# A change to a kernel

A Trainium2 kernel in Tile. Each change is traced through the code before it is run; then its result is given, and at the end why.

## The inputs

From the reference program:

~~~python
D_MODEL = 1024
BATCH = 1
SEQ = 1024
DEPTH = 1
N_MEM = 256
EPS = 1e-6
MLSTM_HEADS = 4
MLSTM_HEAD_DIM = D_MODEL // 4
MLSTM_WIDTH = MLSTM_HEADS * MLSTM_HEAD_DIM
QKV_BLOCK = 4
CONV_WIDTH = 4
CHUNK = 64
ATTN_HEADS = 8
ATTN_HEAD_DIM = D_MODEL // 16
ATTN_WIDTH = ATTN_HEADS * ATTN_HEAD_DIM
ROPE_DIM = ATTN_HEAD_DIM // 4
ROPE_THETA = 500000.0
DILATED_PATTERNS = ((128, 1), (512, 4), (2048, 16))
BAND_BLOCK = 128
XATTN_HEADS = 4
XATTN_HEAD_DIM = D_MODEL // 8
XATTN_WIDTH = XATTN_HEADS * XATTN_HEAD_DIM
MIX_WIDTH = MLSTM_WIDTH + ATTN_WIDTH + XATTN_WIDTH
IN_SIZES = [MLSTM_WIDTH] * 3 + [ATTN_WIDTH] * 4 + [XATTN_WIDTH] * 2
IN_WIDTH = sum(IN_SIZES)
IN_OFFSETS = [int(o) for o in np.cumsum(IN_SIZES)[:-1]]
kernel_name = "hymba_mlstm_dilated_memory_block"
_first_inputs = setup_inputs
_narrow_inputs = setup_inputs
~~~

The reference program's inputs, by name, type and shape:

~~~text
x: float32 [1, 1024, 1024]
mem: float32 [1, 256, 1024]
g_norm: float32 [1, 1024]
w_in: float32 [1, 1024, 6144]
conv_w: float32 [1, 4, 1024]
conv_b: float32 [1, 1024]
w_q_blk: float32 [1, 256, 4, 4]
w_k_blk: float32 [1, 256, 4, 4]
w_v_blk: float32 [1, 256, 4, 4]
w_gate: float32 [1, 3072, 8]
b_gate: float32 [1, 8]
g_head: float32 [1, 1024]
skip: float32 [1, 1024]
g_mem: float32 [1, 1024]
w_mem_kv: float32 [1, 1024, 1024]
w_out: float32 [1, 2048, 1024]
g_final: float32 [1024]
~~~

## The kernel

This version passes the check below.

~~~python
from contextlib import ExitStack
import numpy as np
import concourse.bass as bass
import concourse.tile as tile
from concourse import mybir
from concourse._compat import with_exitstack
F32 = mybir.dt.float32
F32R = mybir.dt.float32r
I32 = mybir.dt.int32
AF = mybir.ActivationFunctionType
ALU = mybir.AluOpType
AX = mybir.AxisListType
P = 128
T = 1024
FILL_AT = [[1, 0, 0, 0], [1, 0, 0, 0], [1, 0, 0, 0], [1, 1, 0, 0]]
FILL_GATE = 2
FILL_HEAD = (1, 2)
KC = 8
EPS = 1e-6
ADD, SUB, MUL, MAX, MIN = ALU.add, ALU.subtract, ALU.mult, ALU.max, ALU.min
@with_exitstack
def hymba_kernel(ctx: ExitStack, tc: tile.TileContext, x, mem, chv, w_all, w_out,
                 wbd, wgt, bgt, g_fin, c_mask, c_cos, c_sin, c_id, c_tri, c_bd,
                 out, dbg=None):
    nc = tc.nc
    V, S, G, PE = nc.vector, nc.scalar, nc.gpsimd, nc.tensor
    base = ctx.enter_context(tc.tile_pool(name="base", bufs=1))
    ps = ctx.enter_context(tc.tile_pool(name="ps", bufs=1, space=bass.MemoryType.PSUM))
    dr = ctx.enter_context(tc.tile_pool(name="dr", bufs=1, space=bass.MemoryType.DRAM))
    def dump(name, ap):
        if dbg is not None and name in dbg:
            nc.sync.dma_start(dbg[name], ap)
    uid = [0]
    def nm(s):
        uid[0] += 1
        return f"{s}_{uid[0]}"
    def pj():
        return ps.tile([P, 512], F32, name=nm("pj"), tag="pj", bufs=2)
    def s1():
        return ps.tile([P, 512], F32, name=nm("s1"), tag="s1", bufs=3)
    def tp():
        return ps.tile([P, 512], F32, name=nm("tp"), tag="tp", bufs=2)
    def po():
        return ps.tile([P, 512], F32, name=nm("po"), tag="po", bufs=1)
    def g4(dt=F32, n=1024):
        return base.tile([P, n], dt, name=nm("g"), tag="g", bufs=NG)
    NG = 14
    def t2k(dt=F32):
        return base.tile([P, 512], dt, name=nm("t2k"), tag="t2k", bufs=6)
    def x4(shape, dt=F32):
        return base.tile(shape, dt, name=nm("x4"), tag="x4", bufs=3)
    def tagged(tag, shape, dt=F32, bufs=1):
        return base.tile(shape, dt, name=nm(tag), tag=tag, bufs=bufs)
    def split(hi, lo, src, eng_lo=None):
        S.activation(hi, src, AF.Copy)
        (eng_lo or V).tensor_tensor(lo, src, hi.bitcast(F32), op=SUB)
    def newton_rsqrt(pool, r, v, shape, tag):
        a = pool.tile(shape, F32, name=nm(tag), tag=tag + "a", bufs=2)
        V.tensor_scalar(r.bitcast(I32), v.bitcast(I32), -0.5, float(0x5F3759DF), op0=MUL, op1=ADD)
        for _ in range(3):
            V.tensor_tensor(a, r, r, op=MUL)
            V.scalar_tensor_tensor(a, a, -0.5, v, op0=MUL, op1=MUL)
            V.scalar_tensor_tensor(r, a, 1.5, r, op0=ADD, op1=MUL)
    ident = base.tile([P, P], F32, name="ident")
    chv_s = base.tile([P, KC, 9], F32, name="chv_s")
    nc.sync.dma_start(ident, c_id)
    nc.sync.dma_start(chv_s, chv)
    G_NORM, G_MEM, CW, CB, G_HEAD, SKIP = 0, 1, 2, 6, 7, 8
    hch = base.tile([P, KC, 7], F32, name="hch")
    V.tensor_scalar(hch, chv_s[:, :, 2:9], 0.5, None, op0=MUL)
    def col(i, j):
        return chv_s[:, j, i:i + 1]
    def hcol(i, j):
        return hch[:, j, i - 2:i - 1]
    def wload(src):
        raw = base.tile([P, 1024], F32, name=nm("wr"), tag="wr", bufs=2)
        nc.sync.dma_start(raw, src)
        hi = base.tile([P, 1024], F32R, name=nm("wh"), tag="wh", bufs=2)
        lo = base.tile([P, 1024], F32R, name=nm("wl"), tag="wl", bufs=2)
        split(hi, lo, raw)
        return hi, lo
    def proj_ch(w, ah, al, c0, n, o):
        hi, lo = w
        cs = slice(c0, c0 + n)
        for k in range(KC):
            ks = slice(k * P, (k + 1) * P)
            PE.matmul(o, hi[:, ks], ah(k, cs), start=k == 0, stop=False)
            PE.matmul(o, hi[:, ks], al(k, cs), start=False, stop=False)
            PE.matmul(o, lo[:, ks], ah(k, cs), start=False, stop=k == KC - 1)
    def proj_t(ws, ah, al, tt, o):
        cs = slice(tt * P, (tt + 1) * P)
        nk = 4 * len(ws)
        for k in range(nk):
            hi, lo = ws[k // 4]
            ks = slice((k % 4) * 256, (k % 4) * 256 + 256)
            PE.matmul(o, ah(k, cs), hi[:, ks], start=k == 0, stop=False)
            PE.matmul(o, ah(k, cs), lo[:, ks], start=False, stop=False)
            PE.matmul(o, al(k, cs), hi[:, ks], start=False, stop=k == nk - 1)
    def h8(dt):
        return base.tile([P, 2, T], dt, name=nm("h8"), tag="hn", bufs=8)
    hnh2 = [h8(F32R) for _ in range(4)]
    hnl2 = [h8(F32R) for _ in range(4)]
    hnh = [hnh2[k // 2][:, k % 2, :] for k in range(KC)]
    hnl = [hnl2[k // 2][:, k % 2, :] for k in range(KC)]
    def hn_h(k, cs):
        return hnh[k][:, cs]
    def hn_l(k, cs):
        return hnl[k][:, cs]
    pa = pm = pk = base
    def load_norm(src, r0, n):
        tiles = []
        for i in range(n):
            xt = g4()
            nc.sync.dma_start(xt, src[(r0 + i) * P:(r0 + i + 1) * P, :])
            ss = base.tile([P, 1], F32, name=nm("ss"), tag="ss", bufs=4)
            rs = base.tile([P, 1], F32, name=nm("rs"), tag="rs", bufs=4)
            junk = pa.tile([P, T], F32, name=nm("junk"), tag="P7", bufs=1)
            S.activation(junk, xt, AF.Square, accum_out=ss)
            V.tensor_scalar(ss, ss, 1.0 / 1024, EPS, op0=MUL, op1=ADD)
            newton_rsqrt(base, rs, ss, [P, 1], "nr")
            V.tensor_scalar(xt, xt, rs, None, op0=MUL)
            tiles.append(xt)
        return tiles
    def xpose_norm(tiles, k, o, scale, oh, ol):
        for i, xt in enumerate(tiles):
            PE.transpose(o[:, i * P:(i + 1) * P], xt[:, k * P:(k + 1) * P], ident)
        n = len(tiles) * P
        S.activation(oh, o[:, :n], AF.Copy, scale=scale)
        V.scalar_tensor_tensor(ol, o[:, :n], scale, oh.bitcast(F32), op0=MUL, op1=SUB)
    def stp(k):
        return (pj, s1, tp, s1, tp, s1)[k % 6]()
    for half in range(2):
        xts = load_norm(x, 4 * half, 4)
        for k in range(KC):
            hs = slice(half * 512, half * 512 + 512)
            xpose_norm(xts, k, stp(k), col(G_NORM, k), hnh[k][:, hs], hnl[k][:, hs])
    dump("hnh0", hnh[0].bitcast(F32))
    def silu2(o, dst):
        th = t2k()
        S.activation(th, o, AF.Tanh, scale=0.5)
        V.scalar_tensor_tensor(dst, th, 1.0, o, op0=ADD, op1=MUL)
    om_d = [[dr.tile([P, 4, 256], F32, name=f"om{h}_{c}", tag=f"om{h}_{c}") for c in range(2)] for h in range(4)]
    zm_d = [[dr.tile([P, 512], F32, name=f"zm{j}_{c}", tag=f"zm{j}_{c}") for c in range(2)] for j in range(8)]
    def fill_om(h):
        ws = [wload(w_all[16 + 2 * h + i]) for i in range(2)]
        for t2 in range(4):
            o = pj()
            for i in range(2):
                proj_t(ws, hn_h, hn_l, 2 * t2 + i, o[:, i * 256:(i + 1) * 256])
            st = t2k()
            S.activation(st, o, AF.Tanh, scale=0.5)
            r = 2 * (t2 % 2)
            nc.sync.dma_start(om_d[h][t2 // 2][:, r:r + 2, :], st.rearrange("p (a b) -> p a b", a=2))
    def fill_zm(j):
        w = wload(w_all[8 + j])
        for c in range(2):
            o = pj()
            proj_ch(w, hn_h, hn_l, c * 512, 512, o)
            st = t2k()
            silu2(o, st)
            nc.sync.dma_start(zm_d[j][c], st)
    fillers = [lambda h=h: fill_om(h) for h in range(4)] + [lambda j=j: fill_zm(j) for j in range(8)]
    fill_at = FILL_AT
    fillers.pop()()
    fillers.pop()()
    NB_IN = 48
    mts = load_norm(mem, 0, 2)
    mh = [g4(F32R) for _ in range(2)]
    ml = [g4(F32R) for _ in range(2)]
    for k in range(KC):
        sl = slice((k % 4) * 256, (k % 4) * 256 + 256)
        xpose_norm(mts, k, stp(k), col(G_MEM, k), mh[k // 4][:, sl], ml[k // 4][:, sl])
    def m_h(k, cs):
        return mh[k // 4][:, (k % 4) * 256 + cs.start:(k % 4) * 256 + cs.stop]
    def m_l(k, cs):
        return ml[k // 4][:, (k % 4) * 256 + cs.start:(k % 4) * 256 + cs.stop]
    kxh, kxl, vxh, vxl = g4(F32R), g4(F32R), g4(F32R), g4(F32R)
    for h in range(4):
        w = wload(w_all[NB_IN + h])
        o = pj()
        proj_ch(w, m_h, m_l, 0, 256, o[:, :256])
        split(kxh[:, h * 256:(h + 1) * 256], kxl[:, h * 256:(h + 1) * 256], o[:, :256])
    for c in range(2):
        ws = [wload(w_all[NB_IN + 4 + 2 * c + i]) for i in range(2)]
        o = pj()
        for kt in range(2):
            proj_t(ws, m_h, m_l, kt, o[:, kt * 256:(kt + 1) * 256])
        v3 = o.rearrange("p (k c) -> p k c", k=2)
        dst = [t.rearrange("p (k c) -> p k c", k=2)[:, :, c * 256:(c + 1) * 256] for t in (vxh, vxl)]
        S.activation(dst[0], v3, AF.Copy)
        V.tensor_tensor(dst[1], v3, dst[0].bitcast(F32), op=SUB)
    y_d = [dr.tile([P, T], F32, name=f"yd{i}", tag=f"yd{i}") for i in range(8)]
    def pt_split(o, n):
        th = pa.tile([P, 512], F32R, name=nm("pth"), tag="pth", bufs=2)
        tl = pa.tile([P, 512], F32R, name=nm("ptl"), tag="ptl", bufs=2)
        split(th[:, :n], tl[:, :n], o[:, :n])
        return th, tl
    XS = 128.0 ** -0.5
    for h in range(4):
        w = wload(w_all[40 + h])
        qh, ql = g4(F32R), g4(F32R)
        for half in range(2):
            o = pj()
            proj_ch(w, hn_h, hn_l, half * 512, 512, o)
            hs = slice(half * 512, half * 512 + 512)
            split(qh[:, hs], ql[:, hs], o)
        w = wload(w_all[44 + h])
        zs = g4()
        for half in range(2):
            o = pj()
            proj_ch(w, hn_h, hn_l, half * 512, 512, o)
            silu2(o, zs[:, half * 512:half * 512 + 512])
        for half in range(2):
            ksl = slice(h * 256, (h + 1) * 256)
            mx = pa.tile([P, 4], F32, name=nm("mx"), tag="mx", bufs=2)
            ls = pa.tile([P, 4], F32, name=nm("ls"), tag="ls", bufs=2)
            pr = g4()
            for i2 in range(2):
                sc = s1()
                for i in range(2):
                    ts = slice((4 * half + 2 * i2 + i) * P, (4 * half + 2 * i2 + i + 1) * P)
                    oi = sc[:, i * 256:(i + 1) * 256]
                    PE.matmul(oi, qh[:, ts], kxh[:, ksl], start=True, stop=False)
                    PE.matmul(oi, qh[:, ts], kxl[:, ksl], start=False, stop=False)
                    PE.matmul(oi, ql[:, ts], kxh[:, ksl], start=False, stop=True)
                m2 = mx[:, 2 * i2:2 * i2 + 2]
                V.tensor_reduce(m2, sc.rearrange("p (a b) -> p a b", a=2), axis=AX.X, op=MAX)
                V.tensor_scalar(m2, m2, -XS, None, op0=MUL)
                for i in range(2):
                    r = 2 * i2 + i
                    S.activation(pr[:, r * 256:(r + 1) * 256], sc[:, i * 256:(i + 1) * 256], AF.Exp,
                                 bias=mx[:, r:r + 1], scale=XS, accum_out=ls[:, r:r + 1])
            V.reciprocal(ls, ls)
            for i in range(4):
                V.tensor_scalar(pr[:, i * 256:(i + 1) * 256], pr[:, i * 256:(i + 1) * 256],
                                ls[:, i:i + 1], 0.5, op0=MUL, op1=MUL)
            ov = po()
            for kt in range(2):
                o = tp()
                for i in range(4):
                    PE.transpose(o[:, i * P:(i + 1) * P],
                                 pr[:, i * 256 + kt * P:i * 256 + (kt + 1) * P], ident)
                th, tl = pt_split(o, 512)
                vs = slice(kt * 512 + h * P, kt * 512 + (h + 1) * P)
                PE.matmul(ov, vxh[:, vs], th, start=kt == 0, stop=False)
                PE.matmul(ov, vxh[:, vs], tl, start=False, stop=False)
                PE.matmul(ov, vxl[:, vs], th, start=False, stop=kt == 1)
            yt = t2k()
            V.tensor_tensor(yt, ov, zs[:, half * 512:half * 512 + 512], op=MUL)
            nc.sync.dma_start(y_d[4 + h][:, half * 512:half * 512 + 512], yt)
    mask, cos_t, sin_t = x4([P, T]), x4([P, T]), x4([P, T])
    nc.sync.dma_start(mask, c_mask)
    nc.sync.dma_start(cos_t, c_cos)
    nc.sync.dma_start(sin_t, c_sin)
    NSW = 2
    sws = [pa.tile([P, 512], F32, name=f"sw{i}", tag=f"sw{i}") for i in range(NSW)]
    for sw in sws:
        G.memset(sw, 0.0)
    nsw = [0]
    def rope(o, half, scale):
        hs = slice(half * 512, half * 512 + 512)
        qf = t2k()
        S.activation(qf, o, AF.Copy, scale=scale)
        sw = sws[nsw[0] % NSW]
        nsw[0] += 1
        for b in (0, 64):
            nc.sync.dma_start(sw[b:b + 8, :], qf[b + 8:b + 16, :])
            nc.sync.dma_start(sw[b + 8:b + 16, :], qf[b:b + 8, :])
        t1 = t2k()
        G.tensor_tensor(t1, sw, sin_t[:, hs], op=MUL)
        G.tensor_tensor(qf, qf, cos_t[:, hs], op=MUL)
        V.tensor_tensor(qf, qf, t1, op=ADD)
        return qf
    v2 = {}
    for pair in range(4):
        if pair % 2 == 0:
            ws = [wload(w_all[32 + 2 * (pair // 2) + i]) for i in range(2)]
            for hd in range(4):
                v2[2 * pair + hd] = g4(F32R).rearrange("p (k c) -> p k c", k=8)
            for t2 in range(4):
                o = pj()
                for i in range(2):
                    proj_t(ws, hn_h, hn_l, 2 * t2 + i, o[:, i * 256:(i + 1) * 256])
                o3 = o.rearrange("p (k c) -> p k c", k=2)
                for hd in range(4):
                    vt = v2[2 * pair + hd][:, 2 * t2:2 * t2 + 2, :]
                    a, b = (0, 64) if hd % 2 == 0 else (64, 0)
                    src = o3[:, :, hd * 64:(hd + 1) * 64]
                    S.activation(vt[:, :, a:a + 64], src, AF.Copy)
                    V.tensor_tensor(vt[:, :, b:b + 64], src, vt[:, :, a:a + 64].bitcast(F32), op=SUB)
        wq = wload(w_all[24 + pair])
        q2 = [g4(F32R), g4(F32R)]
        for half in range(2):
            hs = slice(half * 512, half * 512 + 512)
            o = pj()
            proj_ch(wq, hn_h, hn_l, half * 512, 512, o)
            qf = rope(o, half, 0.125)
            for hd, (a, b) in enumerate(((0, 64), (64, 0))):
                S.activation(q2[hd][a:a + 64, hs], qf[a:a + 64, :], AF.Copy)
                V.tensor_tensor(q2[hd][b:b + 64, hs], qf[a:a + 64, :],
                                q2[hd][a:a + 64, hs].bitcast(F32), op=SUB)
        wk = wload(w_all[28 + pair])
        kh = [g4(F32R), g4(F32R)]
        kl = [g4(F32R), g4(F32R)]
        for half in range(2):
            hs = slice(half * 512, half * 512 + 512)
            o = pj()
            proj_ch(wk, hn_h, hn_l, half * 512, 512, o)
            kf = rope(o, half, 1.0)
            for hd, (a, b) in enumerate(((0, 64), (64, 0))):
                S.activation(kh[hd][a:a + 64, hs], kf[a:a + 64, :], AF.Copy)
                V.tensor_tensor(kl[hd][a:a + 64, hs], kf[a:a + 64, :],
                                kh[hd][a:a + 64, hs].bitcast(F32), op=SUB)
                G.dma_start(kh[hd][b:b + 64, hs], kh[hd][a:a + 64, hs])
                G.dma_start(kl[hd][b:b + 64, hs], kl[hd][a:a + 64, hs])
        wz = wload(w_all[36 + pair])
        zss = []
        for half in range(2):
            o = pj()
            proj_ch(wz, hn_h, hn_l, half * 512, 512, o)
            zs = pa.tile([P, 512], F32, name=nm("zs"), tag="zs", bufs=2)
            silu2(o, zs)
            zss.append(zs)
        for hd in range(2):
            for half in range(2):
                prs = []
                for i in range(4):
                    tt = 4 * half + i
                    n = (tt + 1) * P
                    ts = slice(tt * P, (tt + 1) * P)
                    pr = pa.tile([P, n], F32, name=nm("pr"), tag=f"P{tt}", bufs=1)
                    mp = -1e38
                    for c in range(0, n, 512):
                        c1 = min(n, c + 512)
                        sc = s1()
                        PE.matmul(sc[:, :c1 - c], q2[hd][:, ts], kh[hd][:, c:c1], start=True, stop=False)
                        PE.matmul(sc[:, :c1 - c], q2[hd][:, ts], kl[hd][:, c:c1], start=False, stop=True)
                        mx = pa.tile([P, 1], F32, name=nm("mx"), tag="mx1", bufs=6)
                        m0 = (7 - tt) * P + c
                        V.tensor_tensor_reduce(pr[:, c:c1], sc[:, :c1 - c], mask[:, m0:m0 + c1 - c], 1.0, mp,
                                               op0=ADD, op1=MAX, accum_out=mx)
                        mp = mx
                    V.tensor_scalar(mx, mx, -1.0, None, op0=MUL)
                    ls = pa.tile([P, 1], F32, name=nm("ls"), tag="ls1", bufs=4)
                    S.activation(pr, pr, AF.Exp, bias=mx, accum_out=ls)
                    V.reciprocal(ls, ls)
                    V.tensor_scalar(pr, pr, ls, 0.5, op0=MUL, op1=MUL)
                    prs.append(pr)
                ov = po()
                nkb = 4 * half + 4
                for kb in range(nkb):
                    i0 = max(0, kb - 4 * half)
                    o = tp()
                    for i in range(i0, 4):
                        PE.transpose(o[:, (i - i0) * P:(i - i0 + 1) * P], prs[i][:, kb * P:(kb + 1) * P], ident)
                    n = (4 - i0) * P
                    th, tl = pt_split(o, n)
                    PE.matmul(ov[:, i0 * P:], v2[2 * pair + hd][:, kb, :], th[:, :n], start=kb == 0, stop=False)
                    PE.matmul(ov[:, i0 * P:], v2[2 * pair + hd][:, kb, :], tl[:, :n], start=False,
                              stop=kb == nkb - 1)
                a, b = (0, 64) if hd == 0 else (64, 0)
                tmp = t2k()
                S.activation(tmp[a:a + 64, :], ov[b:b + 64, :], AF.Copy)
                V.tensor_tensor(tmp[a:a + 64, :], ov[a:a + 64, :], tmp[a:a + 64, :], op=ADD)
                V.tensor_tensor(zss[half][a:a + 64, :], tmp[a:a + 64, :], zss[half][a:a + 64, :], op=MUL)
                for _ in range(fill_at[pair][2 * hd + half]):
                    fillers.pop(0)()
        for half in range(2):
            nc.sync.dma_start(y_d[pair][:, half * 512:half * 512 + 512], zss[half])
    bdm = pm.tile([P, 32], F32, name="bdm")
    nc.sync.dma_start(bdm, c_bd)
    wbd_s = pm.tile([P, 4, KC, 4], F32, name="wbd_s")
    nc.sync.dma_start(wbd_s, wbd)
    wgt_s = pm.tile([P, 24, 8], F32, name="wgt_s")
    nc.sync.dma_start(wgt_s, wgt)
    def expand(i, j, dst):
        G.tensor_tensor(dst.rearrange("p (b c) -> p b c", c=4),
                        wbd_s[:, i, j, :].unsqueeze(1).broadcast_to([P, 32, 4]),
                        bdm.unsqueeze(2).broadcast_to([P, 32, 4]), op=MUL)
    wqk_h = g4(F32R).rearrange("p (j c) -> p j c", j=KC)
    wqk_l = g4(F32R).rearrange("p (j c) -> p j c", j=KC)
    wvg3 = x4([P, KC, 136])
    wvg = [wvg3[:, j, :] for j in range(KC)]
    wg2 = g4(F32R).rearrange("p (j c) -> p j c", j=KC)
    wg2z = t2k()[:, :P]
    G.memset(wg2z, 0.0)
    for j in range(KC):
        wT3 = t2k()
        wT = [wT3[:, i * P:(i + 1) * P] for i in range(3)]
        for i in range(3):
            expand(i, j, wT[i])
        expand(3, j, wvg[j][:, :128])
        o = tp()
        PE.matmul(o[:, :128], wT[0], wT[1], start=True, stop=True)
        PE.matmul(o[:, 128:136], wT[0], wgt_s[:, j, :], start=True, stop=False)
        PE.matmul(o[:, 128:136], wT[1], wgt_s[:, 8 + j, :], start=False, stop=True)
        PE.matmul(o[:, 136:144], wT[2], wgt_s[:, 16 + j, :], start=True, stop=True)
        S.activation(wqk_h[:, j, :], o[:, :128], AF.Copy, scale=1.0 / 16)
        V.scalar_tensor_tensor(wqk_l[:, j, :], o[:, :128], 1.0 / 16, wqk_h[:, j, :].bitcast(F32),
                               op0=MUL, op1=SUB)
        V.tensor_copy(wvg[j][:, 128:136], o[:, 136:144])
        V.tensor_copy(wg2[:, j, :], wg2z)
        for c, b in ((0, 0), (4, 64)):
            V.tensor_copy(wg2[:, j, b:b + 4], o[:, 128 + c:132 + c])
            V.tensor_tensor(wg2[:, j, b + 32:b + 36], o[:, 128 + c:132 + c],
                            wg2[:, j, b:b + 4].bitcast(F32), op=SUB)
    v_d = [[dr.tile([P, 4, 256], F32, name=f"vd{h}_{c}", tag=f"vd{h}_{c}") for c in range(2)] for h in range(4)]
    gx = g4().rearrange("p (j c) -> p j c", j=KC)
    G.memset(gx, 0.0)
    gps2 = [s1(), s1()]
    xc = []
    for j in range(KC):
        w = wload(w_all[j])
        xm = x4([P, 1028])
        G.memset(xm[:, 0:4], 0.0)
        xct = g4()
        xc.append(xct)
        for half in range(2):
            o = pj()
            proj_ch(w, hn_h, hn_l, half * 512, 512, o)
            x0 = half * 512
            S.activation(xm[:, 4 + x0:516 + x0], o, AF.Copy)
            cv = t2k()
            V.tensor_scalar(cv, xm[:, 4 + x0:516 + x0], hcol(CW + 3, j), hcol(CB, j), op0=MUL, op1=ADD)
            for i in range(3):
                V.scalar_tensor_tensor(cv, xm[:, 1 + i + x0:513 + i + x0], hcol(CW + i, j), cv, op0=MUL, op1=ADD)
            th = t2k()
            S.activation(th, cv, AF.Tanh)
            V.scalar_tensor_tensor(xct[:, x0:x0 + 512], th, 1.0, cv, op0=ADD, op1=MUL)
            xch, xcl = tagged("pth", [P, 512], F32R, 2), tagged("ptl", [P, 512], F32R, 2)
            split(xch, xcl, xct[:, x0:x0 + 512])
            vst = t2k().rearrange("p (s c) -> p s c", s=4)
            for s0 in (0, 2):
                sg = 4 * half + s0
                o = po()
                for i in range(2):
                    c0 = 4 + (sg + i) * P
                    PE.matmul(o[:, i * 136:(i + 1) * 136], xm[:, c0:c0 + P], wvg[j], start=True, stop=True)
                o3 = o[:, :272].rearrange("p (s c) -> p s c", s=2)
                S.activation(vst[:, s0:s0 + 2, :], o3[:, :, :128], AF.Copy)
                for c, b in ((0, 0), (4, 64)):
                    V.tensor_tensor(gx[:, sg:sg + 2, b:b + 4], o3[:, :, 128 + c:132 + c],
                                    gx[:, sg:sg + 2, b:b + 4], op=ADD)
            nc.sync.dma_start(v_d[j // 2][half][:, :, (j % 2) * P:(j % 2 + 1) * P], vst)
            if j == 7:
                for si in range(4):
                    PE.matmul(gps2[half][:, si * P:(si + 1) * P], gx[:, 4 * half + si, :], ident,
                              start=False, stop=False)
            PE.matmul(gps2[half], wg2[:, j, :], xch, start=j == 0, stop=False)
            PE.matmul(gps2[half], wg2[:, j, :], xcl, start=False, stop=j == 7)
    dump("xc0", xc[0])
    bg = pm.tile([4, 2], F32, name="bg")
    nc.sync.dma_start(bg, bgt)
    one1 = pm.tile([4, 1], F32, name="one1")
    G.memset(one1, 1.0)
    li, ff, t0 = [x4([4, T]) for _ in range(3)]
    t1r = tagged("P7", [4, T])
    mm = g4()[0:4, :]
    for c in range(2):
        hs = slice(c * 512, c * 512 + 512)
        S.activation(li[:, hs], gps2[c][32:36, :], AF.Identity, bias=bg[:, 0:1])
        V.tensor_tensor(li[:, hs], gps2[c][0:4, :], li[:, hs], op=ADD)
        S.activation(ff[:, hs], gps2[c][96:100, :], AF.Identity, bias=bg[:, 1:2])
        V.tensor_tensor(ff[:, hs], gps2[c][64:68, :], ff[:, hs], op=ADD)
    S.activation(t0, ff, AF.Abs)
    S.activation(t0, t0, AF.Exp, scale=-1.0)
    V.tensor_scalar(t1r, t0, 1.0, None, op0=ADD)
    V.scalar_tensor_tensor(t0, t1r, -1.0, t0, op0=ADD, op1=SUB)
    S.activation(t1r, t1r, AF.Ln)
    V.tensor_tensor(t1r, t1r, t0, op=SUB)
    V.scalar_tensor_tensor(ff, ff, 0.0, t1r, op0=MIN, op1=SUB)
    V.tensor_tensor_scan(mm, ff, li, 0.0, op0=ADD, op1=MAX)
    for c in range(2):
        cs = slice(c * 512, c * 512 + 512)
        V.tensor_tensor_scan(t0[:, cs], one1.broadcast_to([4, 512]), ff[:, cs], 0.0, op0=MUL, op1=ADD)
    stk = g4()
    G.memset(stk, 0.0)
    uu = t1r
    V.tensor_tensor(uu, t0, mm, op=SUB)
    V.tensor_tensor(stk[0:4, :], li, t0, op=SUB)
    S.activation(stk[32:36, 0:512], stk[0:4, 0:512], AF.Exp, bias=uu[:, 511:512])
    S.activation(stk[64:68, 512:1024], uu[:, 512:1024], AF.Exp, bias=mm[:, 511:512])
    S.activation(stk[96:100, :], mm, AF.Exp, scale=-1.0)
    u_d = dr.tile([4, T], F32, name="u_d")
    nc.sync.dma_start(u_d, uu)
    dump("mm", mm)
    dump("uu", uu)
    for _ in range(FILL_GATE):
        fillers.pop(0)()
    gcol = pk.tile([P, 8, 4, 4], F32, name="gcol")
    for half in range(2):
        o = tp()
        for i in range(4):
            PE.transpose(o[:, i * P:(i + 1) * P], stk[:, (4 * half + i) * P:(4 * half + i + 1) * P], ident)
        V.tensor_copy(gcol[:, 4 * half:4 * half + 4, :, :],
                      o.rearrange("p (s q c) -> p s q c", s=4, q=4)[:, :, :, 0:4])
    acc = [None] * 4
    def get_acc():
        for i in range(4):
            acc[i] = h8(F32)
            nc.sync.dma_start(acc[i], x[2 * i * P:(2 * i + 2) * P, :].rearrange("(a p) d -> p a d", p=P))
    def final(i):
        ss = base.tile([P, 2], F32, name=nm("fss"), tag="fss", bufs=2)
        rs = base.tile([P, 2], F32, name=nm("frs"), tag="frs", bufs=2)
        for a in range(2):
            junk = g4()
            S.activation(junk, acc[i][:, a, :], AF.Square, accum_out=ss[:, a:a + 1])
        V.tensor_scalar(ss, ss, 1.0 / 1024, EPS, op0=MUL, op1=ADD)
        newton_rsqrt(base, rs, ss, [P, 2], "fnr")
        for a in range(2):
            ot = g4()
            V.scalar_tensor_tensor(ot, acc[i][:, a, :], rs[:, a:a + 1], gf, op0=MUL, op1=MUL)
            nc.sync.dma_start(out[(2 * i + a) * P:(2 * i + a + 1) * P, :], ot)
    def out_group(g, yh, yl):
        if g == 1:
            ws = []
            for nq in range(4):
                raw = base.tile([P, 1024], F32, name=nm("wr"), tag="wr", bufs=2)
                nc.sync.dma_start(raw, w_out[g, nq])
                hi, lo = g4(F32R), g4(F32R)
                split(hi, lo, raw)
                ws.append((hi, lo))
            for t2 in range(4):
                for nq in range(4):
                    o = pj()
                    for i in range(2):
                        proj_t([ws[nq]], yh, yl, 2 * t2 + i, o[:, i * 256:(i + 1) * 256])
                    dst = acc[t2][:, :, nq * 256:(nq + 1) * 256]
                    V.tensor_tensor(dst, o.rearrange("p (a b) -> p a b", a=2), dst, op=ADD)
                final(t2)
            return
        for nq in range(4):
            w = wload(w_out[g, nq])
            for t2 in range(4):
                o = pj()
                for i in range(2):
                    proj_t([w], yh, yl, 2 * t2 + i, o[:, i * 256:(i + 1) * 256])
                dst = acc[t2][:, :, nq * 256:(nq + 1) * 256]
                V.tensor_tensor(dst, o.rearrange("p (a b) -> p a b", a=2), dst, op=ADD)
    def out_split(g, load):
        yh = [h8(F32R) for _ in range(2)]
        yl = [h8(F32R) for _ in range(2)]
        for i in range(4):
            split(yh[i // 2][:, i % 2, :], yl[i // 2][:, i % 2, :], load(i))
        out_group(g, lambda k, cs: yh[k // 2][:, k % 2, cs], lambda k, cs: yl[k // 2][:, k % 2, cs])
    def out_ax(g):
        def load(i):
            raw = base.tile([P, 1024], F32, name=nm("wr"), tag="wr", bufs=2)
            nc.sync.dma_start(raw, y_d[4 * g + i])
            return raw
        out_split(2 + g, load)
    def out_m(g):
        out_split(g, lambda i: xc[4 * g + i])
    def head(h):
        cst = None
        for c in range(2):
            cs = slice(c * 512, c * 512 + 512)
            ub = t2k()
            nc.sync.dma_start(ub, u_d[h:h + 1, cs].broadcast_to([P, 512]))
            ud = t2k().rearrange("p (a b) -> p a b", a=4)
            G.tensor_tensor(ud, ub.rearrange("p (a b) -> p a b", a=4),
                            tri.unsqueeze(1).broadcast_to([P, 4, P]), op=ADD)
            xh, xl = g4(F32R).rearrange("p (d t) -> p d t", d=2), g4(F32R).rearrange("p (d t) -> p d t", d=2)
            qh, ql = g4(F32R).rearrange("p (d t) -> p d t", d=2), g4(F32R).rearrange("p (d t) -> p d t", d=2)
            for d in range(2):
                split(xh[:, d, :], xl[:, d, :], xc[2 * h + d][:, cs])
            for d in range(2):
                o = pj()
                j = 2 * h + d
                PE.matmul(o, wqk_h[:, j, :], xh[:, d, :], start=True, stop=False)
                PE.matmul(o, wqk_h[:, j, :], xl[:, d, :], start=False, stop=False)
                PE.matmul(o, wqk_l[:, j, :], xh[:, d, :], start=False, stop=True)
                split(qh[:, d, :], ql[:, d, :], o)
            vr = x4([P, 4, 256])
            nc.sync.dma_start(vr, v_d[h][c])
            vh = x4([P, 4, 258], F32R)
            vl = x4([P, 4, 258], F32R)
            V.tensor_copy(vh[:, :, 256:258], onz)
            V.tensor_copy(vl[:, :, 256:258], zrz)
            split(vh[:, :, :256], vl[:, :, :256], vr)
            omt = g4().rearrange("p (s c) -> p s c", s=4)
            nc.sync.dma_start(omt, om_d[h][c])
            wts = []
            for s in range(4):
                n = (4 - s) * P
                sg = 4 * c + s
                o = s1()
                for d in range(2):
                    ss = slice(s * P, (s + 1) * P)
                    PE.matmul(o[:, :n], xh[:, d, ss], qh[:, d, s * P:], start=d == 0, stop=False)
                    PE.matmul(o[:, :n], xh[:, d, ss], ql[:, d, s * P:], start=False, stop=False)
                    PE.matmul(o[:, :n], xl[:, d, ss], qh[:, d, s * P:], start=False, stop=d == 1)
                e = t2k()
                bias = gcol[:, sg, 0, h:h + 1]
                S.activation(e[:, :P], ud[:, s, :], AF.Exp, bias=bias)
                if n > P:
                    S.activation(e[:, P:n], ub[:, (s + 1) * P:512], AF.Exp, bias=bias)
                V.tensor_tensor(e[:, :n], o[:, :n], e[:, :n], op=MUL)
                wh = tagged(("pth", "P3", "P1", "P0")[s], [P, n], F32R, 2 if s == 0 else 1)
                wl = tagged(("ptl", "P2", "sw0", "sw1")[s], [P, n], F32R, 2 if s == 0 else 1)
                split(wh, wl, e[:, :n])
                wts.append((wh, wl))
            if c == 0:
                cps = [s1(), s1()]
                for s in range(4):
                    o = tp()
                    for d in range(2):
                        PE.transpose(o[:, d * P:(d + 1) * P], xc[2 * h + d][:, s * P:(s + 1) * P], ident)
                    gs = gcol[:, s, 1, h:h + 1]
                    xg = tagged("P4" if s % 2 == 0 else "P7", [P, 2, 256], F32R)
                    xgh, xgl = xg[:, 0, :], xg[:, 1, :]
                    S.activation(xgh, o[:, :256], AF.Copy, scale=gs)
                    V.scalar_tensor_tensor(xgl, o[:, :256], gs, xgh.bitcast(F32), op0=MUL, op1=SUB)
                    for d in range(2):
                        od = cps[d][:, :258]
                        dsl = slice(d * P, (d + 1) * P)
                        PE.matmul(od, xgh[:, dsl], vh[:, s, :], start=s == 0, stop=False)
                        PE.matmul(od, xgh[:, dsl], vl[:, s, :], start=False, stop=False)
                        PE.matmul(od, xgl[:, dsl], vh[:, s, :], start=False, stop=s == 3)
                ch = tagged("P5", [P, 2, 258], F32R)
                cl = tagged("P6", [P, 2, 258], F32R)
                for d in range(2):
                    split(ch[:, d, :], cl[:, d, :], cps[d][:, :258])
                cst = (ch, cl)
            gt = omt
            dens = pm.tile([P, 4], F32, name=nm("dens"), tag="dens", bufs=2)
            st6 = pm.tile([P, 4, 6], F32, name=nm("st6"), tag="st6", bufs=2)
            mv = pm.tile([P, 4, 2], F32, name=nm("mv"), tag="mv", bufs=2)
            for b in range(4):
                bs = slice(b * P, (b + 1) * P)
                ci = None
                if c == 1:
                    o = tp()
                    for d in range(2):
                        PE.matmul(o[:, :258], qh[:, d, bs], cst[0][:, d, :], start=d == 0, stop=False)
                        PE.matmul(o[:, :258], qh[:, d, bs], cst[1][:, d, :], start=False, stop=False)
                        PE.matmul(o[:, :258], ql[:, d, bs], cst[0][:, d, :], start=False, stop=d == 1)
                    ci = tagged("P4" if b % 2 == 0 else "P7", [P, 258])
                    S.activation(ci, o[:, :258], AF.Copy, scale=gcol[:, 4 + b, 2, h:h + 1])
                o = po()
                for s in range(b + 1):
                    wh, wl = wts[s]
                    w0 = (b - s) * P
                    PE.matmul(o[:, :258], wh[:, w0:w0 + P], vh[:, s, :], start=s == 0, stop=False)
                    PE.matmul(o[:, :258], wh[:, w0:w0 + P], vl[:, s, :], start=False, stop=False)
                    PE.matmul(o[:, :258], wl[:, w0:w0 + P], vh[:, s, :], start=False, stop=s == b)
                num = o
                if ci is not None:
                    V.tensor_tensor(ci, o[:, :258], ci, op=ADD)
                    num = ci
                V.tensor_copy(dens[:, b:b + 1], num[:, 256:257])
                V.scalar_tensor_tensor(gt[:, b, :], omt[:, b, :], 1.0, num[:, :256], op0=ADD, op1=MUL)
                V.bn_stats(st6[:, b, :], gt[:, b, :])
                V.bn_aggr(mv[:, b, :], st6[:, b, :])
            rd = pm.tile([P, 4], F32, name=nm("rd"), tag="rd", bufs=2)
            vv = pm.tile([P, 4], F32, name=nm("vv"), tag="vv", bufs=2)
            rr = pm.tile([P, 4], F32, name=nm("rr"), tag="rr", bufs=2)
            V.scalar_tensor_tensor(rd, dens, -1.0, dens, op0=MUL, op1=MAX)
            V.tensor_tensor(rd, rd, gcol[:, 4 * c:4 * c + 4, 3, h], op=MAX)
            V.reciprocal(rd, rd)
            V.tensor_tensor(vv, rd, rd, op=MUL)
            V.tensor_tensor(vv, vv, mv[:, :, 1], op=MUL)
            V.tensor_scalar(vv, vv, 4.0 * EPS, None, op0=ADD)
            newton_rsqrt(pm, rr, vv, [P, 4], "hr")
            V.tensor_tensor(rr, rr, rd, op=MUL)
            V.scalar_tensor_tensor(vv, mv[:, :, 0], -1.0, rr, op0=MUL, op1=MUL)
            for b in range(4):
                V.tensor_scalar(gt[:, b, :], gt[:, b, :], rr[:, b:b + 1], vv[:, b:b + 1], op0=MUL, op1=ADD)
            for d in range(2):
                j = 2 * h + d
                zt = tagged("zs", [P, 512], F32, 2)
                nc.sync.dma_start(zt, zm_d[j][c])
                sx = t2k()
                S.activation(sx, xc[j][:, cs], AF.Copy, scale=hcol(SKIP, j))
                o = tp()
                for b in range(4):
                    PE.transpose(o[:, b * P:(b + 1) * P], gt[:, b, d * P:(d + 1) * P], ident)
                V.scalar_tensor_tensor(sx, o, hcol(G_HEAD, j), sx, op0=MUL, op1=ADD)
                V.tensor_tensor(xc[j][:, cs], sx, zt, op=MUL)
    tri = pm.tile([P, P], F32, name="tri")
    nc.sync.dma_start(tri, c_tri)
    onz = pm.tile([P, 4, 2], F32, name="onz")
    zrz = pm.tile([P, 4, 2], F32, name="zrz")
    G.memset(zrz, 0.0)
    G.memset(onz, 0.0)
    G.memset(onz[:, :, 0:1], 1.0)
    def fill(n):
        for _ in range(n):
            fillers.pop(0)()
    head(0)
    fill(FILL_HEAD[0])
    head(1)
    fill(FILL_HEAD[1])
    assert not fillers
    head(2)
    get_acc()
    out_ax(0)
    head(3)
    out_ax(1)
    out_m(0)
    gf = g4()
    nc.sync.dma_start(gf, g_fin.broadcast_to([P, T]))
    out_m(1)
def _constants():
    pos = np.arange(T, dtype=np.float32)
    inv = (np.float32(500000.0) ** (-np.arange(0, 16, 2, dtype=np.float32) / np.float32(16))).astype(np.float32)
    ang = (pos[:, None] * inv[None, :]).astype(np.float64)
    cos = np.ones((P, T), np.float32)
    sin = np.zeros((P, T), np.float32)
    for b in (0, 64):
        for i in range(8):
            cos[b + i] = cos[b + 8 + i] = np.cos(ang[:, i])
            sin[b + i] = -np.sin(ang[:, i])
            sin[b + 8 + i] = np.sin(ang[:, i])
    d = np.arange(P)[:, None] + 896 - np.arange(T)[None, :]
    c = ((d >= 0) & (d <= 128)).astype(np.int64) + ((d >= 0) & (d <= 512) & (d % 4 == 0)) + \
        ((d >= 0) & (d % 16 == 0))
    mask = np.where(c > 0, np.log(np.maximum(c, 1)), -1e30).astype(np.float32)
    ident = np.eye(P, dtype=np.float32)
    tri = np.where(np.arange(P)[None, :] >= np.arange(P)[:, None], 0.0, -1e30).astype(np.float32)
    bd = (np.arange(P)[:, None] // 4 == np.arange(32)[None, :]).astype(np.float32)
    return {"c_mask": mask, "c_cos": cos, "c_sin": sin, "c_id": ident, "c_tri": tri, "c_bd": bd}
def _layout(a):
    def ch_block(w, c0):
        return w[:, c0:c0 + 128].reshape(8, 128, 128).transpose(1, 0, 2).reshape(128, 1024)
    def t_block(w, c0, half):
        return w[512 * half:512 * half + 512, c0:c0 + 256].reshape(4, 128, 256).transpose(1, 0, 2).reshape(128, 1024)
    w = a["w_in"][0]
    blocks = [ch_block(w, j * 128) for j in range(8)]
    blocks += [ch_block(w, 1024 + j * 128) for j in range(8)]
    blocks += [t_block(w, 2048 + h * 256, i) for h in range(4) for i in range(2)]
    blocks += [ch_block(w, 3072 + j * 128) for j in range(4)]
    blocks += [ch_block(w, 3584 + j * 128) for j in range(4)]
    blocks += [t_block(w, 4096 + h * 256, i) for h in range(2) for i in range(2)]
    blocks += [ch_block(w, 4608 + j * 128) for j in range(4)]
    blocks += [ch_block(w, 5120 + j * 128) for j in range(4)]
    blocks += [ch_block(w, 5632 + j * 128) for j in range(4)]
    wm = a["w_mem_kv"][0]
    blocks += [ch_block(wm, j * 128) for j in range(4)]
    blocks += [t_block(wm, 512 + h * 256, i) for h in range(2) for i in range(2)]
    w_all = np.stack(blocks)
    wo = a["w_out"][0]
    w_out = wo.reshape(4, 4, 128, 4, 256).transpose(0, 3, 2, 1, 4).reshape(4, 4, 128, 1024)
    def pc(v):
        return v.reshape(8, 128).T
    chv = np.stack([pc(a["g_norm"][0]), pc(a["g_mem"][0])] + [pc(a["conv_w"][0][i]) for i in range(4)] +
                   [pc(a["conv_b"][0]), pc(a["g_head"][0]), pc(a["skip"][0])], axis=2)
    def bd(wb, tr):
        wb = wb.reshape(8, 32, 4, 4)
        if tr:
            wb = wb.transpose(0, 1, 3, 2)
        return wb.reshape(8, 128, 4).transpose(1, 0, 2)
    wbd = np.stack([bd(a["w_q_blk"][0], True), bd(a["w_k_blk"][0], True), bd(a["w_v_blk"][0], True),
                    bd(a["w_v_blk"][0], False)], axis=1)
    wgt = a["w_gate"][0].reshape(24, 128, 8).transpose(1, 0, 2)
    bgt = a["b_gate"][0].reshape(2, 4).T
    return {"x": a["x"][0], "mem": a["mem"][0], "chv": chv, "w_all": w_all, "w_out": w_out, "wbd": wbd,
            "wgt": wgt, "bgt": bgt, "g_fin": a["g_final"].reshape(1, 1024)}
_ORDER = ["x", "mem", "chv", "w_all", "w_out", "wbd", "wgt", "bgt", "g_fin",
          "c_mask", "c_cos", "c_sin", "c_id", "c_tri", "c_bd"]
def kernel(**inputs):
    import concourse.bacc as _bacc
    from concourse.bass_utils import run_bass_kernel_spmd as _run
    host = _layout({k: np.asarray(v) for k, v in inputs.items()})
    host.update(_constants())
    nc = _bacc.Bacc("TRN2", target_bir_lowering=False, num_devices=1)
    arrays, args = {}, []
    for name in _ORDER:
        a = np.ascontiguousarray(host[name])
        arrays[f"in_{name}_dram"] = a
        args.append(nc.dram_tensor(f"in_{name}_dram", a.shape, mybir.dt.from_np(a.dtype),
                                   kind="ExternalInput").ap())
    o = nc.dram_tensor("out_0_dram", (T, 1024), F32, kind="ExternalOutput").ap()
    with tile.TileContext(nc) as tc:
        hymba_kernel(tc, *args, o)
    r = _run(nc, [arrays], core_ids=[0])
    return r.results[0]["out_0_dram"].reshape(1, T, 1024)
~~~

## The check

Each version is built for the chip and then run in the instruction-level simulator with its race detector on. The run must end, and the outputs must be finite and agree with the reference within bounds. A version can fail by a data race, a semaphore race, a deadlock, NaN or inf, wrong values, a read of memory that it has not written, or a refusal by the build. The simulator fills memory that was never written with NaN and refuses most reads of bytes that still belong to an earlier tile. Tile gives a tile its slot at its first write; tiles of one tag take their slots in the order in which the code first writes them, while other ready work may be reordered; a deadlock over slots is found when the kernel is built.

## Change 1, to the kernel above

~~~diff
--- before.py
+++ after.py
@@ -12,9 +12,9 @@
 AX = mybir.AxisListType
 P = 128
 T = 1024
-FILL_AT = [[1, 0, 0, 0], [1, 0, 0, 0], [1, 0, 0, 0], [1, 1, 0, 0]]
+FILL_AT = [[1, 0, 0, 0], [1, 0, 0, 0], [0, 0, 0, 0], [1, 0, 0, 0]]
 FILL_GATE = 2
-FILL_HEAD = (1, 2)
+FILL_HEAD = (2, 2, 1)
 KC = 8
 EPS = 1e-6
 ADD, SUB, MUL, MAX, MIN = ALU.add, ALU.subtract, ALU.mult, ALU.max, ALU.min
@@ -45,8 +45,9 @@
     def g4(dt=F32, n=1024):
         return base.tile([P, n], dt, name=nm("g"), tag="g", bufs=NG)
     NG = 14
+    NT2K = 4
     def t2k(dt=F32):
-        return base.tile([P, 512], dt, name=nm("t2k"), tag="t2k", bufs=6)
+        return base.tile([P, 512], dt, name=nm("t2k"), tag="t2k", bufs=NT2K)
     def x4(shape, dt=F32):
         return base.tile(shape, dt, name=nm("x4"), tag="x4", bufs=3)
     def tagged(tag, shape, dt=F32, bufs=1):
@@ -147,7 +148,7 @@
             o = pj()
             for i in range(2):
                 proj_t(ws, hn_h, hn_l, 2 * t2 + i, o[:, i * 256:(i + 1) * 256])
-            st = t2k()
+            st = tagged("st", [P, 512], F32, 2)
             S.activation(st, o, AF.Tanh, scale=0.5)
             r = 2 * (t2 % 2)
             nc.sync.dma_start(om_d[h][t2 // 2][:, r:r + 2, :], st.rearrange("p (a b) -> p a b", a=2))
@@ -156,8 +157,9 @@
         for c in range(2):
             o = pj()
             proj_ch(w, hn_h, hn_l, c * 512, 512, o)
-            st = t2k()
-            silu2(o, st)
+            st = tagged("st", [P, 512], F32, 2)
+            S.activation(st, o, AF.Tanh, scale=0.5)
+            V.scalar_tensor_tensor(st, st, 1.0, o, op0=ADD, op1=MUL)
             nc.sync.dma_start(zm_d[j][c], st)
     fillers = [lambda h=h: fill_om(h) for h in range(4)] + [lambda j=j: fill_zm(j) for j in range(8)]
     fill_at = FILL_AT
@@ -404,7 +406,15 @@
             V.tensor_copy(wg2[:, j, b:b + 4], o[:, 128 + c:132 + c])
             V.tensor_tensor(wg2[:, j, b + 32:b + 36], o[:, 128 + c:132 + c],
                             wg2[:, j, b:b + 4].bitcast(F32), op=SUB)
-    v_d = [[dr.tile([P, 4, 256], F32, name=f"vd{h}_{c}", tag=f"vd{h}_{c}") for c in range(2)] for h in range(4)]
+    tri = pm.tile([P, P], F32, name="tri")
+    nc.sync.dma_start(tri, c_tri)
+    onz = pm.tile([P, 4, 2], F32, name="onz")
+    zrz = pm.tile([P, 4, 2], F32, name="zrz")
+    G.memset(zrz, 0.0)
+    G.memset(onz, 0.0)
+    G.memset(onz[:, :, 0:1], 1.0)
+    v_d = [[[dr.tile([P, 4, 258], F32, name=f"vd{h}_{c}_{i}", tag=f"vd{h}_{c}_{i}") for i in range(2)]
+            for c in range(2)] for h in range(4)]
     gx = g4().rearrange("p (j c) -> p j c", j=KC)
     G.memset(gx, 0.0)
     gps2 = [s1(), s1()]
@@ -429,7 +439,7 @@
             V.scalar_tensor_tensor(xct[:, x0:x0 + 512], th, 1.0, cv, op0=ADD, op1=MUL)
             xch, xcl = tagged("pth", [P, 512], F32R, 2), tagged("ptl", [P, 512], F32R, 2)
             split(xch, xcl, xct[:, x0:x0 + 512])
-            vst = t2k().rearrange("p (s c) -> p s c", s=4)
+            vst = [t2k(F32R).rearrange("p (s c) -> p s c", s=4) for _ in range(2)]
             for s0 in (0, 2):
                 sg = 4 * half + s0
                 o = po()
@@ -437,11 +447,15 @@
                     c0 = 4 + (sg + i) * P
                     PE.matmul(o[:, i * 136:(i + 1) * 136], xm[:, c0:c0 + P], wvg[j], start=True, stop=True)
                 o3 = o[:, :272].rearrange("p (s c) -> p s c", s=2)
-                S.activation(vst[:, s0:s0 + 2, :], o3[:, :, :128], AF.Copy)
+                split(vst[0][:, s0:s0 + 2, :], vst[1][:, s0:s0 + 2, :], o3[:, :, :128])
                 for c, b in ((0, 0), (4, 64)):
                     V.tensor_tensor(gx[:, sg:sg + 2, b:b + 4], o3[:, :, 128 + c:132 + c],
                                     gx[:, sg:sg + 2, b:b + 4], op=ADD)
-            nc.sync.dma_start(v_d[j // 2][half][:, :, (j % 2) * P:(j % 2 + 1) * P], vst)
+            for i in range(2):
+                vdt = v_d[j // 2][half][i]
+                nc.sync.dma_start(vdt[:, :, (j % 2) * P:(j % 2 + 1) * P], vst[i].bitcast(F32))
+                if j % 2 == 0:
+                    nc.sync.dma_start(vdt[:, :, 256:258], (onz, zrz)[i])
             if j == 7:
                 for si in range(4):
                     PE.matmul(gps2[half][:, si * P:(si + 1) * P], gx[:, 4 * half + si, :], ident,
@@ -571,13 +585,9 @@
                 PE.matmul(o, wqk_h[:, j, :], xl[:, d, :], start=False, stop=False)
                 PE.matmul(o, wqk_l[:, j, :], xh[:, d, :], start=False, stop=True)
                 split(qh[:, d, :], ql[:, d, :], o)
-            vr = x4([P, 4, 256])
-            nc.sync.dma_start(vr, v_d[h][c])
-            vh = x4([P, 4, 258], F32R)
-            vl = x4([P, 4, 258], F32R)
-            V.tensor_copy(vh[:, :, 256:258], onz)
-            V.tensor_copy(vl[:, :, 256:258], zrz)
-            split(vh[:, :, :256], vl[:, :, :256], vr)
+            vh, vl = x4([P, 4, 258], F32R), x4([P, 4, 258], F32R)
+            G.dma_start(vh, v_d[h][c][0])
+            G.dma_start(vl, v_d[h][c][1])
             omt = g4().rearrange("p (s c) -> p s c", s=4)
             nc.sync.dma_start(omt, om_d[h][c])
             wts = []
@@ -657,12 +667,10 @@
             rr = pm.tile([P, 4], F32, name=nm("rr"), tag="rr", bufs=2)
             V.scalar_tensor_tensor(rd, dens, -1.0, dens, op0=MUL, op1=MAX)
             V.tensor_tensor(rd, rd, gcol[:, 4 * c:4 * c + 4, 3, h], op=MAX)
-            V.reciprocal(rd, rd)
+            V.tensor_scalar(rd, rd, 1e15, 2.0 * EPS ** 0.5, op0=MIN, op1=MUL)
             V.tensor_tensor(vv, rd, rd, op=MUL)
-            V.tensor_tensor(vv, vv, mv[:, :, 1], op=MUL)
-            V.tensor_scalar(vv, vv, 4.0 * EPS, None, op0=ADD)
+            V.tensor_tensor(vv, vv, mv[:, :, 1], op=ADD)
             newton_rsqrt(pm, rr, vv, [P, 4], "hr")
-            V.tensor_tensor(rr, rr, rd, op=MUL)
             V.scalar_tensor_tensor(vv, mv[:, :, 0], -1.0, rr, op0=MUL, op1=MUL)
             for b in range(4):
                 V.tensor_scalar(gt[:, b, :], gt[:, b, :], rr[:, b:b + 1], vv[:, b:b + 1], op0=MUL, op1=ADD)
@@ -677,13 +685,6 @@
                     PE.transpose(o[:, b * P:(b + 1) * P], gt[:, b, d * P:(d + 1) * P], ident)
                 V.scalar_tensor_tensor(sx, o, hcol(G_HEAD, j), sx, op0=MUL, op1=ADD)
                 V.tensor_tensor(xc[j][:, cs], sx, zt, op=MUL)
-    tri = pm.tile([P, P], F32, name="tri")
-    nc.sync.dma_start(tri, c_tri)
-    onz = pm.tile([P, 4, 2], F32, name="onz")
-    zrz = pm.tile([P, 4, 2], F32, name="zrz")
-    G.memset(zrz, 0.0)
-    G.memset(onz, 0.0)
-    G.memset(onz[:, :, 0:1], 1.0)
     def fill(n):
         for _ in range(n):
             fillers.pop(0)()
@@ -691,8 +692,9 @@
     fill(FILL_HEAD[0])
     head(1)
     fill(FILL_HEAD[1])
+    head(2)
+    fill(FILL_HEAD[2])
     assert not fillers
-    head(2)
     get_acc()
     out_ax(0)
     head(3)
~~~

### Trace

1. The hunks in order.
   - Constants: `FILL_AT` row 2 becomes all zeros and row 3 becomes `[1, 0, 0, 0]`. `FILL_HEAD` becomes `(2, 2, 1)`.
   - `t2k`: bufs go from 6 to 4.
   - `fill_om` and `fill_zm`: `st` moves to a new tag "st", [P, 512] F32, 2 slots. `silu2` is inlined in place.
   - `tri`, `onz`, `zrz`: allocation and memsets move ahead of the `xc` loop.
   - `v_d`: becomes two DRAM tiles [P, 4, 258] per (h, c).
   - `vst`: two F32R tiles filled by `split`, two DMAs per half, plus constant columns 256:258 for even j.
   - `head`: `vh` and `vl` are loaded by `G.dma_start`; `vr` goes.
   - Norm: `reciprocal` is replaced by MIN with 1e15 and a multiply; one final multiply goes.
   - Driver: a third `fill` after `head(2)`, with the assert after it.

2. Does the filler count still empty the list? The list has 4 `fill_om` and 8 `fill_zm`, 12 in all. Two calls of `fillers.pop()()` take the tail, zm7 and zm6, leaving 10: om0, om1, om2, om3, zm0, zm1, zm2, zm3, zm4, zm5. The new draws are 1+1+0+1 = 3 in attention, 2 at the gate, and 2+2+1 = 5 around the heads. That is 10, so `assert not fillers` holds and no pop meets an empty list.

3. Space: "t2k" loses 2 slots of 2048 bytes, and "st" gains 2 slots of 2048 bytes. The sum in SBUF is unchanged; `tri`, `onz` and `zrz` only move in the code. `v_d` lies in DRAM.

4. Do four "t2k" slots lock up? In the `xc` loop one half takes `cv`, `th`, `vst[0]`, `vst[1]`: exactly 4. `th` and `cv` end with the `xct` write, and the `vst` tiles end with their stores, none of which needs a further t2k tile. The next `cv` therefore gets a slot. In `rope` the tiles are `qf` and `t1`. In the gate-weight loop `wg2z` holds one and `wT3` rolls over the other three. In `head`, `ud` stays live over the four `e` tiles and `ub` over the first three, which leaves the `e` tiles at least two slots; each `e` ends at its `split`. `sx` comes after. No cycle appears.

5. Is "st" safe in place? `S.activation(st, o, AF.Tanh, scale=0.5)` writes, then `V.scalar_tensor_tensor(st, st, 1.0, o, ...)` reads the same elements it writes, with identical patterns and one PSUM input. The result is (tanh+1)·o, as in `silu2`. Tile tracks the dependency between the two engines.

6. Are all 258 columns of each `v_d` tile written? For h = 0, j = 0 writes 0:128 and 256:258, and j = 1 writes 128:256. For h = 3, j = 6 and j = 7 do the same. `(onz, zrz)[i]` puts 1, 0 into the high part and 0, 0 into the low part, as the removed `tensor_copy` lines did. `onz` and `zrz` are memset before the loop under those names, so each column has a writer before `head` loads it.

7. Is the load into F32R legal? The destination dtype differs from the F32 source, so the DMA casts; the Trainium skill's DMA page ties casts to the GpSimd queue, and `G.dma_start` is that queue. The high values are already rounded by `split`. Tag "x4" has 3 slots: `mask`, `cos_t`, `sin_t`, then `wvg3` with rolling `xm` in the loop, then `li`, `ff`, `t0`, then `vh` and `vl`. The earlier ones are finished by then.

8. Does the norm algebra hold? Formerly rr = rd·(rd²·var + 4·EPS)^(-1/2) with rd = 1/den, which equals (var + 4·EPS·den²)^(-1/2). Now `rd` becomes min(den, 1e15)·2·EPS^0.5; its square is 4·EPS·den², at most 4e24, finite in fp32. `vv` adds the variance, and `rr` is the same quantity. The mean term uses `rr` as before. This agrees.

9. Which fillers have run before each head needs them? `head(h)` reads `om_d[h][c]`, and for d = 0, 1 reads `zm_d[j][c]` with j = 2h + d.
   - Attention: pair 0 pops om0, pair 1 pops om1, pair 2 pops nothing, pair 3 pops om2.
   - Gate: `for _ in range(FILL_GATE)` pops om3 and zm0.
   - `head(0)` then reads om0, zm0 and zm1.

10. Has zm1 any other writer before that? The writer of `zm_d[1]` is `nc.sync.dma_start(zm_d[j][c], st)` inside `fill_zm(1)`. Its pop is the first of `fill(FILL_HEAD[0])`, which stands after `head(0)`. The two early tail pops wrote zm7 and zm6 only. So `nc.sync.dma_start(zt, zm_d[j][c])` with h = 0, d = 1, c = 0 reads a DRAM tile that nothing has written. Tile orders accesses by code order, so the later write is held behind this read rather than feeding it. In the earlier version attention popped om0 to om3 and zm0, and the gate popped zm1 and zm2, so the read was covered.

11. The later heads: `fill(2)` after `head(0)` pops zm1 and zm2, yet `head(1)` needs zm2 and zm3, so zm3 is unwritten too. After `head(1)` come zm3 and zm4, while `head(2)` needs zm4 and zm5; zm5 is written after it. `head(3)` uses zm6 and zm7, written early. The omission occurs for three heads.

12. Weighing: the pools, the V staging and the norm close. The shifted filler schedule makes `head(0)` load `zm_d[1]` before its writer on every schedule. The unwritten tile is met at the load itself, before its contents reach `V.tensor_tensor(xc[j][:, cs], sx, zt, op=MUL)` and spread as NaN. The forecast is a read of memory never written; a NaN report or a complaint over the unplaced tile is the less likely form of the same fault.

Verdict before the run: it reads memory that it has not written, or goes out of bounds (chance of passing: 3 in 100).

### Result

The version produced NaN or inf.

~~~text
NonfiniteError: zm1_0_351 has 65536 nan elements, 100%
~~~

## Trying a fix

Steps 10 and 11 found it: `zm1_0` is `zm_d[1][0]`, and 65536 = 128·512 is the whole tile, unwritten at `head(0)`; 351 is likely a generated suffix. Queue order `om`, then two `zm` per head suits the changed draws and cures zm3 and zm5 too.

~~~diff
--- before.py
+++ after.py
@@ -162,5 +162,6 @@
             V.scalar_tensor_tensor(st, st, 1.0, o, op0=ADD, op1=MUL)
             nc.sync.dma_start(zm_d[j][c], st)
-    fillers = [lambda h=h: fill_om(h) for h in range(4)] + [lambda j=j: fill_zm(j) for j in range(8)]
+    fillers = [f for h in range(4) for f in (lambda h=h: fill_om(h), lambda j=2 * h: fill_zm(j),
+                                             lambda j=2 * h + 1: fill_zm(j))]
     fill_at = FILL_AT
     fillers.pop()()
~~~

The tail pops still take zm7 and zm6. Five draws before `head(0)` give om0, zm0, zm1, om1, zm2; then zm3, om2; then zm4, zm5; then om3. Every head is covered, and all ten are drawn. No tile or slot count changes. The remaining risk is a fault hidden until now, chiefly in the casting loads of `vh` and `vl`, which look sound. Chance of passing: 87 in 100.

The patched version passed the check.

The passing run confirms that the reordered list cures the fault: each head's `om` and `zm` tiles are drawn before that head. It does not show the result on a chip, where the patched version was not run. All the draw counts of the change stay. What is given up is the old list order, so `om1`, `om2` and `om3` are drawn later. Another place is the counts: in the old order, six, eight and ten draws before the first three heads would also do.

## Why change 1 failed

The code decides the case: a DRAM buffer must be filled, in code order, before the head that loads it. Each head runs `nc.sync.dma_start(zt, zm_d[j][c])` with j = 2h + d. Before the change, seven draws came ahead of the first head, and one and two more ahead of the next two, so the old list order was enough.

A chip would multiply by whatever DRAM held, so it is harmed by the code's order (not run).

The trace in hindsight. The forecast had the real cause. Steps 9 and 10 decided it, and their recount holds. Step 11's further gaps, at `head(1)` and `head(2)`, also stand in the code, though the run stopped at the first; the patched version has neither.

Step 12 misjudged the report: it called NaN "the less likely form", and NaN is what the check printed.

The failing run was past the build, where a deadlock over slots is found, so it also settles the slots and the space of steps 3 and 4; it leaves the values of steps 7 and 8 open. The patched version keeps the four `t2k` slots, the GpSimd casting loads and the new norm, so the closings of steps 4, 7 and 8 are borne out by its pass, under the simulator only.

To carry over. When a change moves draws from an ordered list of deferred producers, list which item each draw pops and compare it with the buffers each consumer reads; an empty list at the end proves the count, not the order.
